# A change to a kernel

A Trainium2 kernel in Tile for eight cores. Each change is traced through the code before it is run; then its result is given, and at the end why.

## The inputs

From the reference program:

~~~python
D_MODEL = 1024
BATCH = 1
SEQ = 512
DEPTH = 1
CHUNK = 64
Q_BLOCK = 128
EPS = 1e-6
H_A = 4
DH_A = 64
W_A = H_A * 2 * DH_A
H_B = 8
DH_B = 64
W_B = H_B * DH_B
H_I = 4
D_I = 64
TOPK_MAX = 256
N_MEM = 256
H_X = 4
DH_X = D_MODEL // H_X
N_GROUPS = 4
EXP_PER_GROUP = 8
N_EXPERTS = N_GROUPS * EXP_PER_GROUP
TOP_K_INNER = 2
D_EXPERT = 512
MOE_BLOCK = 256
IN_WIDTHS = (H_A * 2 * DH_A, H_A * 2 * DH_A, H_A * 2 * DH_A, H_B * DH_B, DH_B, DH_B, H_I * D_I, D_I, H_I)
D_IN = sum(IN_WIDTHS)
IN_SPLITS = tuple(sum(IN_WIDTHS[:i + 1]) for i in range(len(IN_WIDTHS) - 1))
kernel_name = "hybrid_diff_dsa_hiermoe_block"
_drawn_inputs = setup_float32
def setup_float32(seed: int = 0) -> dict:
    key = jax.random.key(0)
    ks = jax.random.split(key, 32)
    def nrm(k, shape, scale):
        return jax.random.normal(k, shape, jnp.float32) * scale
    def gain(k, shape):
        return 1.0 + 0.02 * jax.random.normal(k, shape, jnp.float32)
    L, D = DEPTH, D_MODEL
    return {
        "x": nrm(ks[0], (BATCH, SEQ, D), 1.0),
        "mem": nrm(ks[1], (BATCH, N_MEM, D), 1.0),
        "mix_norm": gain(ks[2], (L, D)),
        "w_in": nrm(ks[3], (L, D, D_IN), D ** -0.5),
        "lam_q1": nrm(ks[4], (L, DH_A), 0.1),
        "lam_k1": nrm(ks[5], (L, DH_A), 0.1),
        "lam_q2": nrm(ks[6], (L, DH_A), 0.1),
        "lam_k2": nrm(ks[7], (L, DH_A), 0.1),
        "diff_subln": gain(ks[8], (L, 2 * DH_A)),
        "w_branch_a": nrm(ks[9], (L, W_A, D), W_A ** -0.5),
        "w_branch_b": nrm(ks[10], (L, W_B, D), W_B ** -0.5),
        "w_gate": nrm(ks[11], (L, D, 2 * D), D ** -0.5),
        "b_gate": nrm(ks[12], (L, 2 * D), 0.02),
        "w_out": nrm(ks[13], (L, D, D), D ** -0.5),
        "cross_norm": gain(ks[14], (L, D)),
        "mem_norm": gain(ks[15], (L, D)),
        "w_cq": nrm(ks[16], (L, D, D), D ** -0.5),
        "w_ckv": nrm(ks[17], (L, D, 2 * D), D ** -0.5),
        "w_co": nrm(ks[18], (L, D, D), D ** -0.5),
        "ffn_norm": gain(ks[19], (L, D)),
        "w_group": nrm(ks[20], (L, D, N_GROUPS), D ** -0.5),
        "b_group": nrm(ks[21], (L, N_GROUPS), 0.01),
        "w_router": nrm(ks[22], (L, D, N_EXPERTS), D ** -0.5),
        "b_router": nrm(ks[23], (L, N_EXPERTS), 0.01),
        "w1": nrm(ks[24], (L, N_EXPERTS, D, D_EXPERT), D ** -0.5),
        "w3": nrm(ks[25], (L, N_EXPERTS, D, D_EXPERT), D ** -0.5),
        "w2": nrm(ks[26], (L, N_EXPERTS, D_EXPERT, D), D_EXPERT ** -0.5),
        "final_norm": gain(ks[27], (D,)),
    }
def setup_float32(seed=0):
    import zlib
    import numpy as np
    out = dict(_drawn_inputs(seed))
    spreads = {}
    factors = {'lam_q2': 2.759,
     'b_gate': 4.429,
     'cross_norm': 6.169,
     'mem_norm': 8.0,
     'b_group': 56.736,
     'b_router': 33.808,
     'final_norm': 9.706,
     'ffn_norm': 8.0}
    for name, (base, spread) in spreads.items():
        noise = np.random.default_rng([zlib.crc32(name.encode()), seed]).standard_normal(out[name].shape)
        drawn = base * np.exp(spread * noise) if base else spread * noise
        out[name] = __import__('jax').numpy.asarray(drawn.astype(out[name].dtype))
    for name, factor in factors.items():
        out[name] = (out[name] * factor).astype(out[name].dtype)
    return out
def setup_inputs():
    return {k: jnp.asarray(v).astype(jnp.bfloat16) for k, v in setup_float32(0).items()}
~~~

## The kernel

This version passes the check below. Parts that the changes do not touch are left out, as marked.

~~~python
import numpy as np
from concourse import mybir
import concourse.bass as bass
from concourse.alu_op_type import AluOpType as A
BF = mybir.dt.bfloat16
F32 = mybir.dt.float32
F16 = mybir.dt.float16
AF = mybir.ActivationFunctionType
AX = mybir.AxisListType
GROUPS = [list(range(8))]
CORES = ("core_a", "core_b", "hbm")
NEG = -30000.0
def input_shard_spec():
    return {
        "w1": (None, CORES, None, None),
        "w3": (None, CORES, None, None),
        "w2": (None, CORES, None, None),
    }
def _tables():
# ... lines 20 to 26 left out
    onl = np.repeat((p < 64).astype(np.float32)[:, None], 128, 1)
# ... lines 28 to 30 left out
        for hf in range(2)
    ]
    c16 = np.concatenate(
        [eye] + [s.astype(np.float32) for s in sels] + [tri, onl, np.repeat(np.repeat(np.arange(1, 65), 2)[None], 128, 0)], 1
    ).astype(np.float16)
    tab = np.zeros((8, 128, 768 + 1280 + 256), np.float16)
    for c in range(8):
        h, par = c // 2, c % 2
        sl = 2.0 ** (-2.0 * (h + 1))
        off = 0
        for t, K in enumerate((256, 512)):
            chunk = 4 * t + par + 2 * (p // 64)
            tok = 64 * chunk + p % 64
            k = np.arange(K)
            b = -sl * np.abs(tok[:, None] - k[None]) + np.where(chunk[:, None] >= k[None] // 64, 0.0, NEG)
            tab[c, :, off : off + K] = b
            off += K
        sl = 2.0 ** (-(c + 1.0))
        for i in range(4):
            K = 128 * (i + 1)
            tok = 128 * i + p
            tab[c, :, off : off + K] = -sl * np.abs(tok[:, None] - np.arange(K)[None])
            off += K
        key = (p // 64)[:, None] * 256 + np.arange(256)[None]
        tab[c, :, off:] = np.where(key // 64 <= c, 0.0, NEG)
    return eye, c32, c16, tab
ENDS = {
    "eye": 99, "c16": 99, "c32": 99, "ones": 99, "identb": 99, "mhalf": 99, "vcol": 99, "wrt32": 10, "gfrow": 99,
    "brow": 99, "vrow": 4, "wrt": 8, "x_sb": 0, "xod": 7, "win": 4, "tab": 6, "lamv": 4, "subl": 4, "mem_sb": 4,
    "wkv": 4, "wkh": 4, "wkl": 4, "memT": 4, "wg": 6, "wa": 8, "wb": 8, "wo": 8, "xgh": 6, "xgl": 6, "rb": 6,
    "kiT": 1, "qi": 1, "rl0": 1, "rl1": 1, "isc": 6, "cur": 6, "srt": 6, "mn": 6, "eq": 6, "gt": 6, "on256": 6,
    "cum": 6, "cz2": 6, "mk": 6, "mka": 6, "kd": 4, "qd": 4, "vd": 4, "kbvs": 6, "kbva": 6, "kb2": 6, "qraw": 4, "gzp": 6, "vb": 6,
    "qb": 6, "yas": 7, "ybs": 7, "junk": 4, "sub32": 5, "kvs": 8, "kvh": 8, "kva": 9, "vva": 9, "gas0": 7, "gas1": 7, "gat0": 8,
    "gat1": 8, "yar": 8, "yac": 8, "xoT": 8, "pxo": 6, "wcq": 9, "wco": 9, "w1": 13, "w3": 13, "w2": 13, "ybr": 8, "ybc": 8,
    "h1": 9, "h2": 10, "h2r": 14, "gts": 10, "x2r": 13, "P": 13, "Pg": 13, "xe": 13, "ye": 13, "PgT": 13, "ysd": 13,
    "yrv": 14, "h3": 14, "hbt": 13, "qxs": 9, "pT": 9, "ma": 8, "y0": 5, "y1": 5, "ed00": 5, "ed01": 5, "ed10": 5,
    "ed11": 5, "eTd0": 5, "eTd1": 5, "ysq0": 5, "ysq1": 5, "qst": 6, "kbl": 6, "rmb": 8, "kvf": 8, "wz": 99, "gz0": 6, "gz1": 6,
}
TOP = {"yar", "gat0", "wrt", "xoT", "gfrow", "ones", "eye", "identb", "wa", "wb", "wo", "wcq", "wco", "kva", "vva", "w1", "w3", "w2", "c16", "c32", "wrt32"}
LIMIT = 212800
DOUBLE = {"sg"}
class Alloc:
    def __init__(self, pool):
        self.pool, self.phase, self.live, self.seen, self.top = pool, 0, [], {}, 0
    def tile(self, shape, dt, name, tag=None, end=None):
        key = tag or name
        sz = int(np.prod(shape[1:])) * (4 if dt == F32 else 2)
        sz = (sz + 31) // 32 * 32
        nb = 2 if key in DOUBLE else 1
        ent = self.seen.get(key)
        if ent is None or ent["end"] < self.phase:
            if end is None:
                end = ENDS.get(key, 99 if sz <= 256 else self.phase)
            assert end >= self.phase, name
            offs = []
            for _ in range(nb):
                busy = sorted((o, o + z) for o, z, e in self.live if e >= self.phase)
                if key in TOP:
                    off = LIMIT - sz
                    for a, b in sorted(busy, key=lambda t: -t[1]):
                        if b <= off:
                            break
                        off = min(off, a - sz)
                else:
                    off = 0 if sz <= 256 else 6144
                    for a, b in busy:
                        if a >= off + sz:
                            break
                        off = max(off, b)
                self.live.append((off, sz, end))
                offs.append(off)
                self.top = max(self.top, off + sz)
            ent = self.seen[key] = {"end": end, "offs": offs, "n": 0, "sz": sz}
        assert sz <= ent["sz"], name
        off = ent["offs"][ent["n"] % nb]
        ent["n"] += 1
        return self.pool.tile(shape, dt, name=name, tag=f"{key}_{off}_{self.phase}", offset=off)
def kernel(tc, ins, outs):
    nc = tc.nc
    V, S, G, T, SY = nc.vector, nc.scalar, nc.gpsimd, nc.tensor, nc.sync
# ... lines 111 to 122 left out
    sb = tc.sbuf_pool(name="sb", bufs=1)
    pp = tc.psum_pool(name="pp", bufs=8)
    with sb as sb, pp as pp, tc.manual_schedule():
        fp = wp = Alloc(sb)
        def ps_tile(dt=F32, name="ps"):
            return pp.tile([128, 512 if dt == F32 else 1024], dt, name=name, tag="ps")
# ... lines 129 to 131 left out
        for i in range(4):
            SY.dma_start(out=x_sb[:, i, :], in_=xr[:, i, :])
        eye = fp.tile([128, 128], F32, name="eye")
        S.dma_start(out=eye[:], in_=eye_d[:, :])
# ... lines 136 to 146 left out
        S.dma_start(out=vrow[0:8, :], in_=ins["mix_norm"][0].rearrange("(k p) -> k p", p=128))
        ident = eye[:]
        S.preload_act_table(AF.Exp)
        for j, nm in enumerate(["mem_norm", "cross_norm", "ffn_norm"]):
            S.dma_start(out=vrow[8 * j + 8 : 8 * j + 16, :], in_=ins[nm][0].rearrange("(k p) -> k p", p=128))
        S.dma_start(out=vrow[32:48, :], in_=ins["b_gate"][0].rearrange("(k p) -> k p", p=128))
        KBc, VBc, QI, KI, WI, QBc, QD, KD, VD = 0, 64, 128, 384, 448, 452, 516, 644, 772
        win = wp.tile([128, 8, 900], BF, name="win")
        def wslice(col, dst, n):
            SY.dma_start(
                out=win[:, :, dst : dst + n], in_=kp(w_in[0, :, col if not isinstance(col, int) else slice(col, col + n)])
            )
        for j in range(2):
            SY.dma_start(
# ... lines 161 to 163 left out
        tab = fp.tile([128, 2304], F16, name="tab")
        SY.dma_start(
# ... lines 166 to 170 left out
        SY.dma_start(out=tab[:, 0:2048], in_=tab_d[bass.ds(pid, 1), :, 0:2048].rearrange("a p f -> (a p) f"))
        c16 = fp.tile([128, 1024], F16, name="c16")
        SY.dma_start(out=c16[:], in_=c16_d[:, :])
# ... lines 174 to 177 left out
        SY.dma_start(out=c32[:], in_=c32_d[:, :])
        m1c, m2c, swp = [c32[:, 128 * j : 128 * j + 128] for j in range(3)]
        wkv = wp.tile([128, 8, 256], BF, name="wkv")
        for j in range(2):
            SY.dma_start(
# ... lines 183 to 185 left out
        SY.dma_start(out=mem_sb[:], in_=ins["mem"][0].rearrange("(i p) d -> p i d", p=128))
        def load_w(name, src, K, N, pieces=4, gate=None):
            t = wp.tile([128, K, N], BF, name=name)
            sr = kp(src)
            for j in range(pieces):
                n = K // pieces
                after(SY.dma_start(out=t[:, j * n : j * n + n, :], in_=sr[:, j * n : j * n + n, :]), gate)
            return t
        lamv = fp.tile([128, 4, 64], BF, name="lamv")
        for j, nm in enumerate(["lam_q1", "lam_k1", "lam_q2", "lam_k2"]):
# ... lines 196 to 206 left out
        identb = fp.tile([128, 128], BF, name="identb")
        V.tensor_copy(out=identb[:], in_=ident)
        vcol = fp.tile([128, 48], F32, name="vcol")
        gmix, gmem, gcr, gff, bg = vcol[:, 0:8], vcol[:, 8:16], vcol[:, 16:24], vcol[:, 24:32], vcol[:, 32:48]
        def rstd(ss, n, dim, name):
            r = fp.tile([128, n], F32, name=name)
            V.tensor_scalar(out=r[:], in0=ss, scalar1=1.0 / dim, scalar2=1e-6, op0=A.mult, op1=A.add)
            G.tensor_tensor(out=r[:], in0=r[:], in1=mhalf[:, 0:n], op=A.pow)
            return r
        junk = fp.tile([128, 2, 1024], BF, name="junk")
        ss = fp.tile([128, 8], F32, name="ss")
        for i in range(2):
            S.activation(out=junk[:, 0, :], in_=x_sb[:, i, :], func=AF.Square, accum_out=ss[:, i : i + 1])
        V.tensor_tensor_reduce(
# ... lines 221 to 226 left out
            op1=A.add,
            accum_out=ss[:, 2:3],
        )
        pst = [ps_tile(BF) for _ in range(4)]
        for i in range(4):
            for k in range(8):
                c0 = 512 * (k // 4) + 128 * i
                T.transpose(pst[k % 4][:, c0 : c0 + 128], x_sb[:, i, 128 * k : 128 * k + 128], identb[:])
        ps = ps_tile(BF)
        T.transpose(ps[:, 0:8], vrow[0:8, :], identb[0:8, 0:8])
        V.tensor_copy(out=vcol[:, 0:8], in_=ps[:, 0:8])
# ... lines 238 to 245 left out
        S.activation(out=junk[:, 0, :], in_=x_sb[:, 3, :], func=AF.Square, accum_out=ss[:, 3:4])
# ... lines 247 to 253 left out
        rs = rstd(ss[:, 0:4], 4, 1024, "rs")
        fp.phase = 1
        xo = [fp.tile([128, 8, 64], BF, name=f"xo{hl}", end=1) for hl in range(2)]
# ... lines 257 to 259 left out
        for k in range(8):
            for hl in range(2):
                for h in range(2):
                    for r, c in enumerate((KI, QBc)):
# ... lines 264 to 270 left out
        ps = ps_tile(BF)
        T.transpose(ps[:, 0:48], vrow[:], identb[0:48, 0:48])
        S.copy(out=vcol[:, 8:48], in_=ps[:, 8:48])
        cz = tab[:, 2048:2304]
        isc = fp.tile([128, 256], F32, name="isc")
        V.tensor_scalar(out=isc[:], in0=cz, scalar1=1e30, scalar2=None, op0=A.mult)
# ... lines 277 to 280 left out
        ps = ps_tile()
# ... lines 282 to 284 left out
        S.copy(out=qi[:], in_=ps[:, 0:128])
# ... lines 286 to 296 left out
        ps = ps_tile()
# ... lines 298 to 300 left out
        V.tensor_copy(out=wi[:], in_=ps[:, 0:4])
# ... lines 302 to 304 left out
        ps = ps_tile()
# ... lines 306 to 309 left out
        for r in range(2):
            rl = fp.tile([128, 512], F32, name=f"rl{r}")
            S.activation(out=rl[:], in_=psr[r][:], func=AF.Relu)
            for m in range(2):
                V.scalar_tensor_tensor(
# ... lines 315 to 319 left out
                    op1=A.add,
                )
        S.copy(out=rb[:], in_=ps[:])
        for kh in range(2):
            sl = slice(64 * kh, 64 * kh + 64)
            V.tensor_tensor(out=isc[sl, :], in0=isc[sl, :], in1=rb[sl, 256 * kh : 256 * kh + 256], op=A.mult)
        kbvs = fp.tile([128, 64], F32, name="kbvs")
        g_kb = V.tensor_tensor(out=kbvs[:], in0=pskb[:, 0:64], in1=rb[:, bass.ds(pid * 64, 64)], op=A.mult)
        kbva = fp.tile([128, 8, 64], F32, name="kbva")
        kctx = tc.collective(replica_groups=GROUPS, shared_outs=[kbva[:]], sems=1)
        kcc = kctx.__enter__()
        (krv,) = kcc.sems
        kinc = kcc.remote_dma_broadcast_einops(kbva[:], kbvs[:], remote_sem=krv, repeat="R p f -> S p R f")
        wkf = fp.tile([128, 8, 256], F32, name="wkf", end=4)
# ... lines 334 to 336 left out
        for j in range(2):
            sl = slice(4 * j, 4 * j + 4)
            G.tensor_tensor(
                out=wkf[:, sl, :], in0=wkv[:, sl, :], in1=gmem[:, sl].unsqueeze(2).to_broadcast([128, 4, 256]), op=A.mult
            )
        def wk_split(j):
            sl = slice(4 * j, 4 * j + 4)
            S.copy(out=wkh[:, sl, :], in_=wkf[:, sl, :])
            G.tensor_tensor(out=wkl[:, sl, :], in0=wkf[:, sl, :], in1=wkh[:, sl, :], op=A.subtract)
        wg = wp.tile([128, 8, 256], BF, name="wg")
        for a in range(2):
            after(
                SY.dma_start(
# ... lines 350 to 358 left out
        for r in range(2):
            SY.dma_start(out=xod[64 * r : 64 * r + 64, :], in_=ins["x"][0, bass.ds(pid * 64, 64), :])
        brow = fp.tile([128, 36], BF, name="brow")
        SY.dma_start(out=brow[:, 0:4], in_=ins["b_group"][0].partition_broadcast(128))
        SY.dma_start(out=brow[:, 4:36], in_=ins["b_router"][0].partition_broadcast(128))
        wrt = fp.tile([128, 8, 36], BF, name="wrt")
        SY.dma_start(out=wrt[:, :, 0:4], in_=kp(ins["w_group"][0]))
        SY.dma_start(out=wrt[:, :, 4:36], in_=kp(ins["w_router"][0]))
        gfrow = fp.tile([128, 2, 512], BF, name="gfrow")
        for r in range(2):
            for j, v in enumerate((ins["ffn_norm"][0, 512 * r : 512 * r + 512], ins["final_norm"][512 * r : 512 * r + 512])):
                SY.dma_start(out=gfrow[64 * r : 64 * r + 64, j, :], in_=v.partition_broadcast(64))
        wcq = load_w("wcq", ins["w_cq"][0], 8, 1024, gate=g_kb)
        fp.phase = 2
# ... lines 373 to 385 left out
        S.activation(out=cz2[:], in_=cz, func=AF.Identity, bias=negc[:])
        fp.phase = 3
# ... lines 388 to 390 left out
        for j in range(2):
            V.tensor_tensor_reduce(
# ... lines 393 to 398 left out
                op1=A.add,
                accum_out=ls[:, j : j + 1],
            )
        le = fp.tile([128, 2], F32, name="le")
        S.activation(out=le[:], in_=ls[:], func=AF.Exp)
        sub32 = fp.tile([128, 128], F32, name="sub32")
        S.activation(out=sub32[:], in_=subl[:], func=AF.Identity, scale=0.8)
# ... lines 406 to 411 left out
        ps = ps_tile()
        mm8(ps[:], wcol(KD, 128), lambda k, hl: xg[hl][:, k, :])
        kd = fp.tile([128, 512], F32, name="kd")
        S.copy(out=kd[:], in_=ps[:])
# ... lines 416 to 421 left out
        ps = ps_tile()
        mm8(ps[:, 0:256], wcol(QD, 128), lambda k, hl: own(xg[hl][:, k, :]))
        qd = fp.tile([128, 256], F32, name="qd")
        S.activation(out=qd[:], in_=ps[:, 0:256], func=AF.Identity, scale=0.125)
# ... lines 426 to 438 left out
        for kq in range(2):
            p_ = ps_tile(BF)
            for k in range(4):
                for i in range(2):
                    c0 = 256 * k + 128 * i
                    T.transpose(
                        p_[:, c0 : c0 + 128], mem_sb[:, i, 512 * kq + 128 * k : 512 * kq + 128 * k + 128], identb[:]
# ... lines 446 to 450 left out
        V.tensor_tensor(out=nlam[:], in0=le[:, 1:2], in1=le[:, 0:1], op=A.subtract)
        V.tensor_scalar(out=nlam[:], in0=nlam[:], scalar1=-0.2, scalar2=None, op0=A.add)
        qf = fp.tile([128, 512], F32, name="qf", end=4)
        qst = fp.tile([128, 512], F16, name="qst")
        qh2 = fp.tile([128, 512], F16, name="qh2", end=4)
        G.tensor_tensor(out=qf[64:128, :], in0=qraw[64:128, :], in1=rb[64:128, :], op=A.mult)
        g_exp = [None]
        def softmax_e(p_, K, name):
# ... lines 459 to 462 left out
            g_exp[0] = S.activation(out=e[:, 0:K], in_=p_[:, 0:K], func=AF.Exp, bias=nm[:], accum_out=s[:])
            return e, s
        dsc = []
        for t in range(2):
            K = 256 * (t + 1)
            pm = [ps_tile(), ps_tile()]
            for m in range(2):
                mr = slice(64 * m, 64 * m + 64)
# ... lines 471 to 477 left out
        S.activation(out=junk[:, 0, :], in_=mem_sb[:, 0, :], func=AF.Square, accum_out=ss[:, 5 : 6])
        S.activation(out=junk[:, 1, :], in_=mem_sb[:, 1, :], func=AF.Square, accum_out=ss[:, 6 : 7])
        fp.phase = 4
# ... lines 481 to 491 left out
        for t in range(2):
# ... lines 493 to 499 left out
            V.scalar_tensor_tensor(
                out=e0[:, 0:K], in0=e1[:, 0:K], scalar=rho[:], in1=e0[:, 0:K], op0=A.mult, op1=A.add
# ... lines 502 to 514 left out
        rm = rstd(ss[:, 5:7], 2, 1024, "rm")
        yas = fp.tile([128, 8, 2, 64], F16, name="yas")
        ybs = fp.tile([128, 8, 2, 64], F16, name="ybs")
        yst = []
        for t in range(2):
# ... lines 520 to 528 left out
            S.activation(out=ysq[:], in_=o_[:, 0:128], func=AF.Square, scale=r0[:], accum_out=yss[:])
            yst.append((o_, r0, yss))
        rounds(1)
        fp.phase = 5
        yrs = []
        for t in range(2):
            yr = rstd(yst[t][2][:], 1, 128, f"yr{t}")
# ... lines 536 to 546 left out
        kvh = fp.tile([128, 2, 256], F16, name="kvh")
        kvf = fp.tile([128, 256], F32, name="kvf", end=8)
# ... lines 549 to 555 left out
        S.copy(out=kvh[:, 0, :], in_=kvf[:])
        G.tensor_tensor(out=kvh[:, 1, :], in0=kvf[:], in1=kvh[:, 0, :], op=A.subtract)
        rmb = fp.tile([128, 256], F32, name="rmb")
        S.copy(out=rmb[:], in_=psk[:, 256:512])
        S.copy(out=kvs[:], in_=psk[:, 0:256])
        G.tensor_tensor(out=kvs[:], in0=kvs[:], in1=rmb[:], op=A.mult)
        gat0 = fp.tile([128, 8, 64], F32, name="gat0")
        yar = fp.tile([128, 8, 128], F16, name="yar")
        kcc.wait_inc(krv, kinc, acquire=[kbva[:]])
        kctx.__exit__(None, None, None)
        kva = fp.tile([128, 8, 256], F32, name="kva")
        vva = fp.tile([128, 8, 2, 256], F16, name="vva")
        kb2 = fp.tile([128, 512], F16, name="kb2")
        kbl = fp.tile([64, 512], F16, name="kbl")
# ... lines 570 to 574 left out
        ps = ps_tile()
# ... lines 576 to 589 left out
        for t in range(2):
# ... lines 591 to 601 left out
            yf = fp.tile([128, 128], F32, name=f"yf{t}", end=6)
# ... lines 603 to 606 left out
        fp.phase = 6
# ... lines 608 to 632 left out
        ps = ps_tile()
# ... lines 634 to 637 left out
        V.tensor_tensor(out=mn[:, 0:127], in0=ps[:, 126::-1], in1=srt[:, 0:127], op=A.min)
        V.tensor_tensor(out=mn[:, 127:128], in0=ps[:, 127:128], in1=srt[:, 127:128], op=A.max)
        tk = fp.tile([128, 1], F32, name="tk")
        V.tensor_reduce(out=tk[:], in_=mn[:], axis=AX.X, op=A.max)
# ... lines 642 to 644 left out
        V.tensor_scalar(
            out=gt[:], in0=isc[:], scalar1=tk[:], scalar2=0.0, op0=A.is_gt, op1=A.add, accum_out=cnt[:, 0:1]
        )
        V.tensor_scalar(
            out=eq[:], in0=isc[:], scalar1=tk[:], scalar2=0.0, op0=A.is_equal, op1=A.add, accum_out=cnt[:, 1:2]
        )
        psl = ps_tile()
        T.matmul(psl[:, 0:1], m1c, cnt[:, 0:1], start=True, stop=False)
        T.matmul(psl[:, 0:1], m2c, cnt[:, 1:2], start=False, stop=True)
        cum = fp.tile([128, 256], F32, name="cum")
        V.tensor_tensor_scan(out=cum[:], data0=on256[:], data1=eq[:], initial=0.0, op0=A.mult, op1=A.add)
        V.scalar_tensor_tensor(out=gt[:], in0=gt[:], scalar=-NEG, in1=cz2[:], op0=A.mult, op1=A.add)
        lim = fp.tile([128, 1], F32, name="lim")
        V.tensor_scalar(out=lim[:], in0=psl[:, 0:1], scalar1=-1.0, scalar2=128.0, op0=A.mult, op1=A.add)
        V.scalar_tensor_tensor(out=eq[:], in0=cum[:], scalar=lim[:], in1=eq[:], op0=A.is_le, op1=A.mult)
        mk = fp.tile([128, 256], F16, name="mk")
        V.scalar_tensor_tensor(out=mk[:], in0=eq[:], scalar=-NEG, in1=gt[:], op0=A.mult, op1=A.add)
        mka = fp.tile([128, 8, 256], F16, name="mka")
# ... lines 663 to 666 left out
        yar = fp.tile([128, 8, 128], F16, name="yar")
        kva = fp.tile([128, 8, 256], F32, name="kva")
        vva = fp.tile([128, 8, 2, 256], F16, name="vva")
        with tc.collective(
            replica_groups=GROUPS, shared_outs=[mka[:], yar[:], gat0[:], kva[:], vva[:]], sems=2
        ) as cc:
            rvm, rv = cc.sems
            incm = cc.remote_dma_broadcast_einops(mka[:], mk[:], remote_sem=rvm, repeat="R p f -> S p R f")
            inc = cc.remote_dma_broadcast_einops(kva[:], kvs[:], remote_sem=rv, repeat="R p f -> S p R f")
            inc += cc.remote_dma_broadcast_einops(
                vva[:].rearrange("p s a f -> p s (a f)"),
                kvh[:].rearrange("p a f -> p (a f)"),
                remote_sem=rv,
                repeat="R p f -> S p R f",
# ... lines 681 to 688 left out
            cc.wait_inc(rvm, incm, acquire=[mka[:]])
            inc += cc.remote_dma_broadcast_einops(
                yar[:], yas[:].rearrange("p s a t -> p s (a t)"), remote_sem=rv, rearrange="R p S f -> S p R f"
            )
            inc += cc.remote_dma_broadcast_einops(gat0[:], ga0[:], remote_sem=rv, rearrange="R p S f -> S p R f")
            cc.wait_inc(rv, inc, acquire=[yar[:], gat0[:], kva[:], vva[:]])
        wco = wp.tile([128, 8, 1024], BF, name="wco")
        def load_co(j0, j1, gate):
            after(SY.dma_start(out=wco[:, j0:j1, :], in_=kp(ins["w_co"][0])[:, j0:j1, :]), gate)
# ... lines 698 to 716 left out
        xoT = fp.tile([128, 8, 64], F32, name="xoT")
        pxo = ps_tile(BF)
        for k in range(8):
            T.transpose(pxo[:, 128 * k : 128 * k + 128], xod[:, 128 * k : 128 * k + 128], identb[:])
# ... lines 721 to 726 left out
        def sp_T(idx):
            n = 128 * sum(i + 1 for i in idx)
            p_ = ps_tile()
            eT = fp.tile([128, 512], F32, name=f"eTb{idx[0]}", end=6)
# ... lines 731 to 760 left out
        S.copy(out=xoT[:], in_=pxo[:].rearrange("p (k t) -> p k t", k=8)[:, :, 0:64])
        yac = fp.tile([128, 4, 128], F16, name="yac")
        V.tensor_copy(
            out=yac[:],
            in_=yar[:].rearrange("p (h q) f -> p h q f", q=2)[:, :, bass.ds(par, 1), :].rearrange(
# ... lines 766 to 772 left out
        fp.phase = 7
        scr = fp.tile([128, 1], F32, name="scr")
        ybr = fp.tile([128, 8, 128], F16, name="ybr")
        gat1 = fp.tile([128, 8, 64], F32, name="gat1")
        with tc.collective(replica_groups=GROUPS, shared_outs=[ybr[:], gat1[:]], sems=2) as cc:
            rv, rv1 = cc.sems
            inc = cc.remote_dma_broadcast_einops(
                ybr[:], ybs[:].rearrange("p s a t -> p s (a t)"), remote_sem=rv, rearrange="R p S f -> S p R f"
            )
            load_co(2, 3, G.memset(scr[:], 0.0))
            cc.wait_inc(rv, inc, acquire=[ybr[:]])
            inc1 = cc.remote_dma_broadcast_einops(gat1[:], ga1[:], remote_sem=rv1, rearrange="R p S f -> S p R f")
            cc.wait_inc(rv1, inc1, acquire=[gat1[:]])
        fp.phase = 8
        PC = ((0, 2), (2, 5), (5, 8))
        def wmm(W, K, act, kfirst=0, oc=PC):
            tl = [ps_tile() for _ in oc]
            where = [(j, ct - c0) for j, (c0, c1) in enumerate(oc) for ct in range(c0, c1)]
# ... lines 791 to 794 left out
            for n, (k, ct, hl) in enumerate(mms):
# ... lines 796 to 808 left out
        def splits(name, halves):
            tl = []
            for j, (c0, c1) in enumerate(PC):
                src = halves(j)
                h = fp.tile([128, c1 - c0, 64], F16, name=f"{name}h{j}", end=fp.phase)
                l = fp.tile([128, c1 - c0, 64], F16, name=f"{name}l{j}", end=fp.phase)
# ... lines 815 to 818 left out
        ybc = fp.tile([128, 4, 128], F16, name="ybc")
        for r in range(2):
            g_y = V.tensor_copy(
                out=ybc[64 * r : 64 * r + 64, :, :], in_=ybr[64 * r : 64 * r + 64, r::2, :]
            )
        pa = wmm(wa, 4, lambda k, hl: yac[:, k, 64 * hl : 64 * hl + 64])
        ma = fp.tile([128, 8, 64], F32, name="ma")
        for j in range(3):
            V.scalar_tensor_tensor(
                out=hv(ma, j), in0=hv(gat0, j), scalar=1.0, in1=pv(pa, j), op0=A.add, op1=A.mult
            )
        wrt32 = fp.tile([128, 8, 36], F32, name="wrt32")
        S.copy(out=wrt32[:], in_=wrt[:])
        pb = wmm(wb, 4, lambda k, hl: ybc[:, k, 64 * hl : 64 * hl + 64])
        load_co(3, 5, g_y)
        load_co(5, 8, g_y)
        w1 = wp.tile([128, 4, 8, 512], BF, name="w1")
        w3 = wp.tile([128, 4, 8, 512], BF, name="w3")
        def load_e(e, which, gate):
            for t_, nm in which:
                sr = kp(ins[nm][0, e])
                n = 4 if nm != "w2" else 2
                for j in range(2):
                    after(SY.dma_start(out=t_[:, e, n * j : n * j + n, :], in_=sr[:, n * j : n * j + n, :]), gate)
        for e in range(3):
            load_e(e, ((w1, "w1"), (w3, "w3")), g_y)
        after(SY.dma_start(out=w1[:, 3, 0:4, :], in_=kp(ins["w1"][0, 3])[:, 0:4, :]), g_y)
        mgd = fp.tile([128, 8, 64], F32, name="mgd")
        def merged(j):
            V.scalar_tensor_tensor(
                out=hv(mgd, j), in0=hv(gat1, j), scalar=1.0, in1=pv(pb, j), op0=A.add, op1=A.mult
            )
            V.tensor_tensor(out=hv(mgd, j), in0=hv(mgd, j), in1=hv(ma, j), op=A.add)
            return hv(mgd, j)
        ph = wmm(wo, 8, splits("mg", merged), 5)
        h1 = fp.tile([128, 8, 64], F32, name="h1")
        hg = fp.tile([128, 8, 64], F32, name="hg")
        def normed(j):
            V.scalar_tensor_tensor(
                out=hv(h1, j), in0=pv(ph, j), scalar=0.5, in1=hv(xoT, j), op0=A.mult, op1=A.add
            )
            V.tensor_tensor(
                out=hv(hg, j),
                in0=hv(h1, j),
# ... lines 863 to 866 left out
        pq = wmm(wcq, 8, splits("hg", normed), 5, ((0, 4), (4, 8)))
        sq = fp.tile([128, 8, 64], F32, name="sq")
        S.activation(out=sq[:], in_=h1[:], func=AF.Square)
        sd = fp.tile([128, 2, 64], F32, name="sd")
        V.tensor_reduce(out=sd[:, 0, :], in_=sq[:].rearrange("p k t -> p t k"), axis=AX.X, op=A.add)
        V.tensor_copy(out=sd[:, 1, :], in_=sd[:, 0, :])
        p_ = ps_tile()
        T.matmul(p_[:, 0:1], sd[:].rearrange("p a t -> p (a t)"), ones[:, 0:1], start=True, stop=True)
        fp.phase = 9
        qxs = fp.tile([128, 8, 64], F32, name="qxs")
        S.copy(out=qxs[:, 0:4, :], in_=pv(pq, 0, ((0, 4), (4, 8))))
        V.tensor_copy(out=qxs[:, 4:8, :], in_=pv(pq, 1, ((0, 4), (4, 8))))
        r1 = rstd(p_[:, 0:1], 1, 1024, "r1")
        rq = fp.tile([128, 1], F32, name="rq")
        V.tensor_scalar(out=rq[:], in0=r1[:], scalar1=0.0625, scalar2=None, op0=A.mult)
        pT = fp.tile([128, 2, 2, 2, 128], F16, name="pT")
        cs = []
        for a in range(2):
            ps = ps_tile()
            for kk in range(2):
                for r in range(2):
                    ct = 2 * (2 * a + r) + kk
                    T.matmul(
                        ps[64 * r : 64 * r + 64, 0:256], qxs[:, ct, :], kva[:, ct, 0:256], start=kk == 0, stop=kk == 1
# ... lines 891 to 894 left out
        for a in range(2):
# ... lines 896 to 899 left out
            e = fp.tile([128, 256], F32, name=f"ex{a}", end=9)
            s = fp.tile([128, 1], F32, name=f"sx{a}")
            S.activation(out=e[:], in_=ps[:, 0:256], func=AF.Exp, bias=nm[:], scale=rq[:], accum_out=s[:])
# ... lines 903 to 907 left out
        for a in range(2):
# ... lines 909 to 912 left out
            pa_ = [pT[:, a, hl].rearrange("p m t -> p (m t)") for hl in range(2)]
# ... lines 914 to 916 left out
        where = [(j, ct - c0) for j, (c0, c1) in enumerate(PC) for ct in range(c0, c1)]
        for ct in range(8):
            hd = ct // 2
            for mt in range(2):
                for vh, ph_ in ((0, 0), (0, 1), (1, 0)):
                    T.matmul(
                        po[where[ct][0]][:, 64 * where[ct][1] : 64 * where[ct][1] + 64],
                        vva[:, ct, vh, 128 * mt : 128 * mt + 128],
                        pT[:, hd // 2, ph_, mt, 64 * (hd % 2) : 64 * (hd % 2) + 64],
                        start=mt + vh + ph_ == 0,
                        stop=mt == 1 and vh == 1,
                    )
        pc = wmm(wco, 8, splits("ox", lambda j: pv(po, j)), 5)
        h2 = fp.tile([128, 8, 64], F32, name="h2")
        hgd = fp.tile([128, 8, 64], F32, name="hgd", end=10)
        def hgd_piece(j):
            V.tensor_tensor(
                out=hv(hgd, j),
                in0=hv(h2, j),
                in1=gff[:, PC[j][0] : PC[j][1]].unsqueeze(2).to_broadcast([128, PC[j][1] - PC[j][0], 64]),
                op=A.mult,
            )
        for j in range(3):
            V.tensor_tensor(out=hv(h2, j), in0=pv(pc, j), in1=hv(h1, j), op=A.add)
            if j < 2:
                hgd_piece(j)
        fp.phase = 10
        ph2 = [ps_tile(), ps_tile()]
        for ct in (0, 4, 1, 5, 2, 6, 3, 7):
            hb, q = ct // 4, ct % 4
            T.transpose(
                ph2[q // 2][64 * hb : 64 * hb + 64, 128 * (q % 2) : 128 * (q % 2) + 128], h2[:, ct, :], ident
            )
        hgd_piece(2)
        x2s = fp.tile([128, 512], BF, name="x2s")
        hq = fp.tile([128, 512], F32, name="hq")
        hs = fp.tile([128, 2], F32, name="hs")
        for h in range(2):
            sl, sr = slice(256 * h, 256 * h + 256), slice(256 - 256 * h, 512 - 256 * h)
            S.activation(out=hq[:, sl], in_=ph2[h][:, 0:256], func=AF.Square, accum_out=hs[:, h : h + 1])
            V.tensor_tensor(out=x2s[:, sr], in0=ph2[1 - h][:, 0:256], in1=gfrow[:, 0, sr], op=A.mult)
        x2r = fp.tile([128, 8, 512], BF, name="x2r")
        gtr = fp.tile([128, 8, 33], F32, name="gtr", end=11)
        mmr = fp.tile([128, 8, 32], F16, name="mmr", end=13)
        cctx = tc.collective(replica_groups=GROUPS, shared_outs=[x2r[:], mmr[:], gtr[:]], sems=2)
        cc = cctx.__enter__()
        rv, rvg = cc.sems
        inc = cc.remote_dma_broadcast_einops(x2r[:], x2s[:], remote_sem=rv, repeat="R p f -> S p R f")
        h2r = fp.tile([128, 512], F32, name="h2r")
        pr2 = ps_tile()
        plg = ps_tile()
        def logits(k0, k1):
            for k in range(k0, k1):
                for r in range(2):
                    T.matmul(
                        plg[64 * r : 64 * r + 64, 0:36], hgd[:, k, :], wrt32[:, k, :], start=k == 0, stop=k == 7
                    )
        logits(0, 5)
        for h in range(2):
            T.matmul(pr2[:, 0:1], m1c, hs[:, h : h + 1], start=h == 0, stop=h == 1)
        r2 = rstd(pr2[:, 0:1], 1, 1024, "r2")
        logits(5, 8)
        lg = fp.tile([128, 36], F32, name="lg")
        V.scalar_tensor_tensor(out=lg[:], in0=plg[:, 0:36], scalar=r2[:], in1=brow[:], op0=A.mult, op1=A.add)
        ngm = fp.tile([128, 1], F32, name="ngm")
        V.tensor_reduce(out=ngm[:], in_=lg[:, 0:4], axis=AX.X, op=A.max, negate=True)
        ge = fp.tile([128, 4], F32, name="ge")
        gsum = fp.tile([128, 1], F32, name="gsum")
        S.activation(out=ge[:], in_=lg[:, 0:4], func=AF.Exp, bias=ngm[:], accum_out=gsum[:])
        ohm = fp.tile([128, 4], F32, name="ohm")
        V.tensor_scalar(out=ohm[:], in0=lg[:, 0:4], scalar1=ngm[:], scalar2=0.0, op0=A.add, op1=A.is_lt)
        elm = fp.tile([128, 32], F32, name="elm")
        V.scalar_tensor_tensor(
            out=elm[:].rearrange("p (g e) -> p g e", g=4),
            in0=ohm[:].unsqueeze(2).to_broadcast([128, 4, 8]),
            scalar=-1e30,
            in1=lg[:, 4:36].rearrange("p (g e) -> p g e", g=4),
            op0=A.mult,
            op1=A.add,
        )
        t8 = fp.tile([128, 8], F32, name="t8")
        V.max(out=t8[:], in_=elm[:])
        mms = fp.tile([128, 32], F16, name="mms")
        V.tensor_scalar(out=mms[:], in0=elm[:], scalar1=t8[:, 1:2], scalar2=None, op0=A.is_ge)
        inc += cc.remote_dma_broadcast_einops(mmr[:], mms[:], remote_sem=rv, repeat="R p f -> S p R f")
        g_x2 = G.memset(scr[:], 0.0)
        after(SY.dma_start(out=w1[:, 3, 4:8, :], in_=kp(ins["w1"][0, 3])[:, 4:8, :]), g_x2)
        nt1 = fp.tile([128, 1], F32, name="nt1")
        V.tensor_scalar(out=nt1[:], in0=t8[:, 0:1], scalar1=-1.0, scalar2=None, op0=A.mult)
        ew = fp.tile([128, 32], F32, name="ew")
        S.activation(out=ew[:], in_=elm[:], func=AF.Exp, bias=nt1[:])
        den = fp.tile([128, 1], F32, name="den")
        V.scalar_tensor_tensor(
            out=ew[:], in0=elm[:], scalar=t8[:, 1:2], in1=ew[:], op0=A.is_ge, op1=A.mult, accum_out=den[:]
        )
        V.tensor_tensor(out=den[:], in0=den[:], in1=gsum[:], op=A.mult)
        V.reciprocal(out=den[:], in_=den[:])
        gts = fp.tile([128, 33], F32, name="gts")
        S.copy(out=gts[:, 32:33], in_=r2[:])
        V.tensor_scalar(out=gts[:, 0:32], in0=ew[:], scalar1=den[:], scalar2=None, op0=A.mult)
        incg = cc.remote_dma_broadcast_einops(gtr[:], gts[:], remote_sem=rvg, repeat="R p f -> S p R f")
        cc.wait_inc(rv, inc, acquire=[x2r[:], mmr[:]])
        cc.wait_inc(rvg, incg, acquire=[gtr[:]])
        cctx.__exit__(None, None, None)
        for h in range(2):
            S.copy(out=h2r[:, 256 * h : 256 * h + 256], in_=ph2[h][:, 0:256])
        S.preload_act_table(AF.Silu)
        warm(12)
        fp.phase = 11
        own4 = bass.ds(pid * 4, 4)
        ps = ps_tile()
        pf = ps[:, 0:32].rearrange("p (s e) -> p s e", e=4)
        T.matmul(pf, tri, mmr[:, :, own4], start=True, stop=False)
        for j in range(1, 8):
            T.matmul(pf[:, j:8, :], onl, mmr[:, 0 : 8 - j, own4], start=False, stop=j == 7)
        pos = fp.tile([128, 8, 4], F16, name="pos")
        g_x = V.tensor_tensor(out=pos[:], in0=pf, in1=mmr[:, :, own4], op=A.mult)
        w2 = wp.tile([128, 4, 4, 1024], BF, name="w2")
        for e in (0, 1):
            load_e(e, ((w2, "w2"),), g_x)
        load_e(3, ((w3, "w3"),), g_x)
        for e in (2, 3):
            load_e(e, ((w2, "w2"),), g_x)
        gl = fp.tile([128, 8, 4], F32, name="gl")
        r2h = fp.tile([128, 8], BF, name="r2h")
        V.tensor_scalar(out=pos[:], in0=pos[:], scalar1=128.0, scalar2=None, op0=A.add)
        P = fp.tile([128, 8, 2, 64, 2], BF, name="P")
        Pg = fp.tile([128, 8, 2, 64, 2], BF, name="Pg")
        rbs = fp.tile([128, 256], F32, name="rbs", end=13)
        xe = fp.tile([128, 8, 256], BF, name="xe")
        fp.phase = 12
        hbt = fp.tile([128, 4, 4, 64], BF, name="hbt")
        ye = fp.tile([128, 2, 1024], BF, name="ye")
        PgT = fp.tile([128, 2, 8, 64], BF, name="PgT")
        ysd = [fp.tile([128, 8, 256], BF, name=f"ysd{h}", end=13) for h in range(2)]
        cmax = fp.tile([128, 1], F32, name="cmax")
        cint = fp.tile([128, 1], mybir.dt.int32, name="cint")
        iot2 = iot.rearrange("p (c e) -> p c e", e=2)
        def expert_round(first):
            for half in range(2):
                sl = slice(4 * half, 4 * half + 4)
                for pr in range(2):
                    V.tensor_tensor(
                        out=P[:, sl, pr],
                        in0=iot2.unsqueeze(1).to_broadcast([128, 4, 64, 2]),
                        in1=pos[:, sl, 2 * pr : 2 * pr + 2].unsqueeze(2).to_broadcast([128, 4, 64, 2]),
                        op=A.is_equal,
                    )
            if first:
                warm(5)
            for kq in range(4):
                pg = [ps_tile(), ps_tile()]
                for s in range(8):
                    for hb in range(2):
                        T.matmul(
                            pg[hb][:, 0:256],
                            x2r[64 * hb : 64 * hb + 64, s, 128 * kq : 128 * kq + 128],
                            P[64 * hb : 64 * hb + 64, s].rearrange("p a c e -> p (a c e)"),
                            start=s == 0,
                            stop=s == 7,
                        )
                if kq == 0 and first:
                    V.tensor_copy(out=gl[:], in_=gtr[:, :, own4])
                    V.tensor_copy(out=r2h[:], in_=gtr[:, :, 32])
                    V.tensor_tensor(out=r2h[64:128, :], in0=gtr[64:128, :, 32], in1=r2h[64:128, :], op=A.subtract)
                if kq == 0:
                    prb = ps_tile()
                    for s in range(8):
                        T.matmul(
                            prb[:, 0:256],
                            r2h[:, s : s + 1].to_broadcast([128, 128]),
                            P[:, s].rearrange("p a c e -> p (a c e)"),
# ... lines 1089 to 1091 left out
                    S.copy(out=rbs[:], in_=prb[:, 0:256])
                for hb in range(2):
                    V.tensor_tensor(out=xe[:, kq + 4 * hb, :], in0=pg[hb][:, 0:256], in1=rbs[:], op=A.mult)
            if first:
                pcn = ps_tile()
                for s in range(8):
                    T.matmul(pcn[:, 0:32], onl, mmr[:, s, :], start=s == 0, stop=s == 7)
                V.tensor_reduce(out=cmax[:], in_=pcn[:, 0:32], axis=AX.X, op=A.max)
                V.tensor_copy(out=cint[:], in_=cmax[:])
            for pr in range(2):
                G.tensor_tensor(
                    out=Pg[:, :, pr],
                    in0=P[:, :, pr],
# ... lines 1105 to 1107 left out
            def pgt():
                for pr in range(2):
                    ps = ps_tile(BF)
                    for s in range(8):
                        for r in range(2):
                            T.transpose(
                                ps[64 * r : 64 * r + 64, 64 * s : 64 * s + 64],
                                Pg[0:64, s, pr, :, r],
                                identb[0:64, 0:64],
                            )
                    V.tensor_copy(out=PgT[:, pr].rearrange("p s t -> p (s t)"), in_=ps[:, 0:512])
            for pr in range(2):
                for r in range(2):
                    e = 2 * pr + r
                    ps = ps_tile()
                    for wi_, W in enumerate((w1, w3)):
                        for ft in range(4):
                            c0 = 256 * wi_ + 64 * ft
                            for k in (0, 4, 1, 5, 2, 6, 3, 7):
                                T.matmul(
                                    ps[:, c0 : c0 + 64],
                                    W[:, e, k, 128 * ft : 128 * ft + 128],
                                    xe[:, k, 128 * pr + r : 128 * pr + 128 : 2],
# ... lines 1131 to 1135 left out
                    V.tensor_tensor(
                        out=hbt[:, e].rearrange("p f c -> p (f c)"), in0=sg[:], in1=ps[:, 256:512], op=A.mult
# ... lines 1138 to 1140 left out
                for c0, n in ((0, 512), (512, 512)) if pr == 0 else ((0, 256), (512, 256), (256, 256), (768, 256)):
                    ps = ps_tile()
                    for ft in range(4):
                        for r in range(2):
                            e = 2 * pr + r
                            T.matmul(
                                ps[64 * r : 64 * r + 64, 0:n],
                                hbt[:, e, ft, :],
                                w2[:, e, ft, c0 : c0 + n],
                                start=ft == 0,
                                stop=ft == 3,
                            )
                    (S.copy if c0 >= 512 else V.tensor_copy)(out=ye[:, pr, c0 : c0 + n], in_=ps[:, 0:n])
            for h in range(2):
                for s in range(0, 8, 2):
                    ps = ps_tile()
                    for q in range(2):
                        for pr in range(2):
                            for dh in range(2):
                                c0 = 512 * dh + 256 * h
                                T.matmul(
                                    ps[64 * dh : 64 * dh + 64, 256 * q : 256 * q + 256],
                                    PgT[:, pr, s + q, :],
                                    ye[:, pr, c0 : c0 + 256],
                                    start=pr == 0,
                                    stop=pr == 1,
                                )
                    dst = ysd[h][:, s : s + 2, :].rearrange("p s f -> p (s f)")
                    if not first:
                        V.tensor_tensor(out=dst, in0=ps[:], in1=dst, op=A.add)
                    elif s % 4:
                        S.copy(out=dst, in_=ps[:])
                    else:
                        V.tensor_copy(out=dst, in_=ps[:])
        expert_round(True)
# ... lines 1176 to 1182 stand in the diff
                cc.remote_dma_broadcast_einops(yrv[h][:], ysd[h][:], remote_sem=cc.sems[h], rearrange="R p S f -> S p R f")
                for h in range(2)
# ... lines 1185 to 1190 stand in the diff
            with tc.For_i(1, 8, 1):
                V.tensor_scalar(out=pos[:], in0=pos[:], scalar1=-64.0, scalar2=None, op0=A.add)
                expert_round(False)
            with tc.collective(replica_groups=GROUPS, shared_outs=[y[:] for y in yrx], sems=1) as cc:
                inc = 0
                for h in range(2):
                    inc += cc.remote_dma_broadcast_einops(
# ... lines 1198 to 1241 stand in the diff
~~~

## The check

Each version is built for the chip and then run in the instruction-level simulator with its race detector on. The run must end, and the outputs must be finite and agree with the reference within bounds. A version can fail by a data race, a semaphore race, a deadlock, NaN or inf, wrong values, a read of memory that it has not written, or a refusal by the build. The simulator fills memory that was never written with NaN and refuses most reads of bytes that still belong to an earlier tile. Tile gives a tile its slot at its first write; tiles of one tag take their slots in the order in which the code first writes them, while other ready work may be reordered; a deadlock over slots is found when the kernel is built.

## Change 1, to the kernel above

~~~diff
--- before.py
+++ after.py
@@ -1176,7 +1176,6 @@
         fp.phase = 13
         yrv = [fp.tile([128, 8, 256], BF, name=f"yrv{h}", end=14) for h in range(2)]
         yrx = [fp.tile([128, 8, 256], BF, name=f"yrx{h}", end=14) for h in range(2)]
-        most = nc.values_load(cint[0:1, 0:1], min_val=0, max_val=512)
         warm(5)
         with tc.collective(replica_groups=GROUPS, shared_outs=[y[:] for y in yrv], sems=2) as cc:
             incs = [
@@ -1185,6 +1184,45 @@
             ]
             for h in range(2):
                 cc.wait_inc(cc.sems[h], incs[h], acquire=[yrv[h][:]])
+        fp.phase = 14
+        h3 = fp.tile([128, 512], F32, name="h3")
+        hsq = fp.tile([128, 512], F32, name="hsq")
+        hss = fp.tile([128, 2], F32, name="hss")
+        fo = [fp.tile([128, 256], BF, name=f"fo{h}", end=14) for h in range(2)]
+        fin = [fp.tile([128, 8, 256], BF, name=f"fin{h}", end=14) for h in range(2)]
+        halves = [slice(0, 256), slice(256, 512)]
+        def total(y, base):
+            for h, sl in enumerate(halves):
+                ps = ps_tile()
+                for s in range(8):
+                    T.matmul(ps[:, 0:256], identb[:], y[h][:, s, :], start=s == 0, stop=s == 7)
+                V.tensor_tensor(out=h3[:, sl], in0=ps[:, 0:256], in1=base[:, sl], op=A.add)
+                S.activation(out=hsq[:, sl], in_=h3[:, sl], func=AF.Square, accum_out=hss[:, h : h + 1])
+        def finish(name):
+            ps = ps_tile()
+            for h in range(2):
+                T.matmul(ps[:, 0:1], m1c, hss[:, h : h + 1], start=h == 0, stop=h == 1)
+            r3 = rstd(ps[:, 0:1], 1, 1024, name)
+            for h, sl in enumerate(halves):
+                V.scalar_tensor_tensor(
+                    out=fo[h][:], in0=h3[:, sl], scalar=r3[:], in1=gfrow[:, 1, sl], op0=A.mult, op1=A.mult
+                )
+            with tc.collective(replica_groups=GROUPS, shared_outs=[f[:] for f in fin], sems=2) as cc:
+                incs = [
+                    cc.remote_dma_broadcast_einops(fin[h][:], fo[h][:], remote_sem=cc.sems[h], repeat="R p f -> S p R f")
+                    for h in range(2)
+                ]
+                for h in range(2):
+                    cc.wait_inc(cc.sems[h], incs[h], acquire=[fin[h][:]])
+            for h, sl in enumerate(halves):
+                for r in range(2):
+                    (SY if r else S).dma_start(
+                        out=out[0].rearrange("(s t) (r f) -> r t s f", t=64, r=2)[r][:, :, sl],
+                        in_=fin[h][64 * r : 64 * r + 64, :, :],
+                    )
+        total(yrv, h2r)
+        finish("r3")
+        most = nc.values_load(cint[0:1, 0:1], min_val=0, max_val=512)
         with tc.If(most > 0):
             for h in range(2):
                 V.memset(ysd[h][:], 0.0)
@@ -1198,44 +1236,5 @@
                         yrx[h][:], ysd[h][:], remote_sem=cc.sems[0], rearrange="R p S f -> S p R f"
                     )
                 cc.wait_inc(cc.sems[0], inc, acquire=[y[:] for y in yrx])
-            for h in range(2):
-                sl = slice(256 * h, 256 * h + 256)
-                ps = ps_tile()
-                for s in range(8):
-                    T.matmul(ps[:, 0:256], identb[:], yrx[h][:, s, :], start=s == 0, stop=s == 7)
-                V.tensor_tensor(out=h2r[:, sl], in0=ps[:, 0:256], in1=h2r[:, sl], op=A.add)
-        fp.phase = 14
-        h3 = fp.tile([128, 512], F32, name="h3")
-        hsq = fp.tile([128, 512], F32, name="hsq")
-        hss = fp.tile([128, 2], F32, name="hss")
-        for h in range(2):
-            sl = slice(256 * h, 256 * h + 256)
-            ps = ps_tile()
-            for s in range(8):
-                T.matmul(ps[:, 0:256], identb[:], yrv[h][:, s, :], start=s == 0, stop=s == 7)
-            V.tensor_tensor(out=h3[:, sl], in0=ps[:, 0:256], in1=h2r[:, sl], op=A.add)
-            S.activation(out=hsq[:, sl], in_=h3[:, sl], func=AF.Square, accum_out=hss[:, h : h + 1])
-        ps = ps_tile()
-        for h in range(2):
-            T.matmul(ps[:, 0:1], m1c, hss[:, h : h + 1], start=h == 0, stop=h == 1)
-        r3 = rstd(ps[:, 0:1], 1, 1024, "r3")
-        fo = [fp.tile([128, 256], BF, name=f"fo{h}", end=14) for h in range(2)]
-        fin = [fp.tile([128, 8, 256], BF, name=f"fin{h}", end=14) for h in range(2)]
-        for h in range(2):
-            sl = slice(256 * h, 256 * h + 256)
-            V.scalar_tensor_tensor(
-                out=fo[h][:], in0=h3[:, sl], scalar=r3[:], in1=gfrow[:, 1, sl], op0=A.mult, op1=A.mult
-            )
-        with tc.collective(replica_groups=GROUPS, shared_outs=[f[:] for f in fin], sems=2) as cc:
-            incs = [
-                cc.remote_dma_broadcast_einops(fin[h][:], fo[h][:], remote_sem=cc.sems[h], repeat="R p f -> S p R f")
-                for h in range(2)
-            ]
-            for h in range(2):
-                cc.wait_inc(cc.sems[h], incs[h], acquire=[fin[h][:]])
-        for h in range(2):
-            for r in range(2):
-                (SY if r else S).dma_start(
-                    out=out[0].rearrange("(s t) (r f) -> r t s f", t=64, r=2)[r][:, :, 256 * h : 256 * h + 256],
-                    in_=fin[h][64 * r : 64 * r + 64, :, :],
-                )
+            total(yrx, h3)
+            finish("r3x")
~~~

### Trace

1. Hunks in order.
   - Hunk 1 (line 1179) removes `most = nc.values_load(...)` from before the `yrv` collective.
   - Hunk 2 sets `fp.phase = 14` before the `If`. It allocates `h3`, `hsq`, `hss`, `fo0/1`, `fin0/1` there, defines `total` and `finish`, calls `total(yrv, h2r)` and `finish("r3")`, then loads `most` and enters the `If`. It touches the SBUF offsets given by `Alloc`, PSUM tag `ps`, two semaphores per `finish` and DRAM `out`.
   - Hunk 3 removes the addition into `h2r` inside the `If` and the old tail. It puts `total(yrx, h3)` and `finish("r3x")` at the end of the `If`.

2. Move of `values_load`. `cint` is written by `V.tensor_copy(out=cint[:], in_=cmax[:])` in `expert_round(True)`. It is 4 bytes, so `Alloc` gives it 32 bytes and end 99. Nothing writes it again, since the writer stands under `if first:`. The later load reads the same value. `most` comes from `mmr`, which every core receives by the broadcast, so all cores take the same branch and collectives in the branch are matched. Closed by `if first:`.

3. Is the branch taken? `cmax` is the largest count over 32 experts of `onl`-weighted `mmr` sums. Each token marks at least one expert, so the printed lines give a count above zero and `most > 0` holds. In any case the branch is traced when the kernel is built, so its accesses count for slots either way.

4. Arithmetic of the new order. The first `total(yrv, h2r)` gives h3 = Σyrv + h2r. The second gives h3 = Σyrx + h3, in place and element by element with one SBUF and one PSUM input, which the Trainium skill allows for VectorE (at most one PSUM tensor input). This equals the old h2r + Σyrx + Σyrv apart from fp32 rounding. `ysd` is cleared by `V.memset` before the rounds, so `yrx` carries only the rest. Closed.

5. Operands of `finish`. `T.matmul(ps[:, 0:1], m1c, hss[:, h : h + 1], ...)` has h=0 start and h=1 stop, one group in one bank. `r3` and `r3x` are separate 32-byte tiles. `fo` is fully written before each broadcast, and `fin` before each read through `acquire`. In `total`, each bank takes 8 matmuls of 256 columns (1 KiB of 2 KiB). These are the old shapes. Legality is closed.

6. `out` is written twice, by the same slices through the same engines (`S` for r=0, `SY` for r=1). The skill says DMAs on one queue are not ordered by it; the order must come from semaphores. Tile records WAW and inserts them. The second broadcast into `fin` is a separate collective naming `fin` in `shared_outs`, after the first DMA reads. How entry to that collective orders other cores is not printed, so this point stays open.

7. Effect of the earlier `fp.phase = 14`. Question: do tiles still used in the `If` have lifetimes that reach 14? `ENDS` gives `"P": 13, "Pg": 13, "xe": 13, "ye": 13, "PgT": 13, "ysd": 13, "x2r": 13, "hbt": 13`, and `"w1": 13, "w3": 13, "w2": 13`; `rbs` has `end=13`. `expert_round(False)` now runs after the phase-14 allocations, and writes or reads every one of these through the old handles: `out=P[:, sl, pr]`, `x2r[64 * hb : ...]`, `W[:, e, k, ...]`, `out=dst` into `ysd`. Before the change the phase became 14 only after the `If`.

8. What the allocator does at phase 14. `busy` keeps only `e >= self.phase`, so all end-13 tiles count as free. Among the requests at 14 are h3 2048 B, hsq 2048 B, fo 2 × 512 B and fin 2 × 4096 B: 13312 B for these. None of these names is in `TOP`, so each takes the lowest gap from 6144 up. Kept as busy in that region are `h2r` (2048), `yrv` and `yrx` (4 × 4096), and end-99 items.

9. Could all of them still miss the end-13 bytes? Exact offsets depend on left-out lines, but first-fit bounds the answer.
   - `P` is 8·2·64·2·2 = 4096 B, allocated at phase 11, not in `TOP`, at some offset p. If h3, hsq and fo miss it, then p..p+4096 is an open gap at phase 14, so `fin0` lands at p or lower.
   - To miss every end-13 tile, `fin0` needs a 4096 B gap that is also free at phase 13. After first-fit of `yrv0`, `yrv1`, `yrx0`, `yrx1` (each 4096 B) no such gap remains below `yrx1`. So all four would have to lie below `fin0`, and hence below p.
   - That means 16384 B in four gaps below p that were unusable for `P` at phase 11. A tile that was busy at 11 and free at 13 could have blocked them, but the only printed such tile allocated by then is `gtr` (8·33·4 = 1056 B, end 11), while `sg` comes later. One 1056 B tile cannot block four disjoint 4096 B gaps, so `P` would have taken one of them.
   - Hence at least one of h3, hsq, fo, fin overlaps an end-13 tile.

10. Does the space limit matter? The phase-14 sum lies in space considered free and no assert on `LIMIT` stands in `tile`. No refusal for space follows. `sg`, allocated anew in the `If`, would have the same kind of overlap; its line is left out.

11. What the overlap does. `Alloc` returns a tile at a fixed `offset` under a new tag, so h3, fin and the others are new tiles over the bytes of an old one. Tile gives a new tile its slot at its first write, once the overlapping tile has been released, and a release depends on all accessors of that tile. For `P`, `x2r`, `xe` and the rest the last accessors are inside the `If`.

12. The cycle. The new tile's first write, in `total(yrv, h2r)` or `finish("r3")`, stands before the `If` and waits for the release. The release waits for the `If` body. The `If` is one unit, traced after those writes under `tc.manual_schedule()`, and its last lines `total(yrx, h3)` and `finish("r3x")` need h3, hss, fo and fin. So the `If` waits for the first write of the new tile and that write waits for the `If`. Nothing breaks this circle.

13. Alternative symptom: if the new tile were granted the bytes early, `expert_round(False)` would read `x2r`, weights or other end-13 bytes through a dead handle, a refused read. By the release rule in step 11 the slot is not granted early, so the slot cycle comes first.

14. Remaining place: removal of the `h2r` update. `h2r` is now only read, by `total(yrv, h2r)`, and has end 14. `gfrow`, `identb` and `c32` have end 99. These close.

15. Weighing. The arithmetic, operands, counts and branch agreement hold. The open cross-core reuse of `fin` is only possible. The lifetime fault is met on every schedule: phase-14 tiles are laid over end-13 tiles whose last use is in the later `If`. The forecast is a deadlock over slots, found at build, with a refused read of another tile's bytes as the lesser possibility.

Verdict before the run: it deadlocks (chance of passing: 5 in 100).

### Result

The version deadlocked.

~~~text
concourse.bass_interp.DeadlockException: Deadlock detected!
Tile h3_2508 (needed by I-2524, InstTensorTensor from kernel.py::1199) is waiting for a slot of tag 'h3_6144_14' of pool 'sb' (bufs=1); live tiles on the bytes of that tag's free slots: hbt_1921, rbs_1919.
If tiles on the same bytes must be live at the same time, give one of them other bytes, for example with offset= or a larger ring window.
Core 0, ins I-2525, InstActivation from kernel.py::1200 deadlocked waiting for instruction I-2524, InstTensorTensor from kernel.py::1199 to complete in instruction I-2525
Core 0, ins I-2535, InstTensorTensor from kernel.py::1199 deadlocked waiting for instruction I-2524, InstTensorTensor from kernel.py::1199 to start in instruction I-2535
Core 0, ins I-2536, InstActivation from kernel.py::1200 deadlocked waiting for instruction I-2535, InstTensorTensor from kernel.py::1199 to complete in instruction I-2536
Core 0, ins I-2536, InstActivation from kernel.py::1200 deadlocked waiting for instruction I-2525, InstActivation from kernel.py::1200 to start in instruction I-2536
Core 0, ins I-2538, InstMatmult from kernel.py::1204 deadlocked waiting for instruction I-2525, InstActivation from kernel.py::1200 to complete in instruction I-2538
Core 0, ins I-2539, InstMatmult from kernel.py::1204 deadlocked waiting for instruction I-2536, InstActivation from kernel.py::1200 to complete in instruction I-2539
Core 0, ins I-2539, InstMatmult from kernel.py::1204 deadlocked waiting for instruction I-2538, InstMatmult from kernel.py::1204 to start in instruction I-2539
Core 0, ins I-2541, InstTensorScalarPtr from kernel.py::213 deadlocked waiting for instruction I-2539, InstMatmult from kernel.py::1204 to complete in instruction I-2541
Core 0, ins I-2541, InstTensorScalarPtr from kernel.py::213 deadlocked waiting for instruction I-2535, InstTensorTensor from kernel.py::1199 to start in instruction I-2541
Core 0, ins I-2542, InstTensorTensor from kernels/tile_own_a0
~~~

## Trying a fix

Steps 7 to 12 found this. The message's `h3_6144_14` is `h3` at offset 6144, phase 14, over live `hbt_1921` and `rbs_1919`, both end 13. Keeping phase 13 through the `If` supplies disjoint bytes, also for `fin`, `fo`, `hsq` and any `sg`.

~~~diff
--- before.py
+++ after.py
@@ -1185,5 +1185,4 @@
             for h in range(2):
                 cc.wait_inc(cc.sems[h], incs[h], acquire=[yrv[h][:]])
-        fp.phase = 14
         h3 = fp.tile([128, 512], F32, name="h3")
         hsq = fp.tile([128, 512], F32, name="hsq")
~~~

At phase 13 the allocator counts every end-13 tile as busy, so the 13312 new bytes lie beside them, and the `If` meets no later phase. The printed tiles live there sum to about 155 KB and the weights of earlier phases have ended, so gaps should remain under 212800. Still open are the second write of `out` and the second use of `fin` inside the branch. Tile's dependencies and the collective's entry probably order both, so a pass is likely. Chance of passing: 77 in 100.

The patched version was refused by the build.

~~~text
(Matmult: I-1799)Source Kernel "test_kernel:timed_kernel"File "kernel.py",line 947 [INTERNAL_ERROR] [NCC_IBIR151] PSUM partition on transpose matrix multiplication outputs must be 0, got partition 64 instead! - Please open a support ticket at https:/issues/new. You may also be able to obtain more information using the 'XLA_IR_DEBUG' and 'XLA_HLO_DEBUG' environment variables.
~~~

### A second try, on top of the first

The slot cycle is gone: the message names no tile waiting for a slot. It is now a refusal, NCC_IBIR151, at line 947, which the change did not edit: a transpose's output starts at PSUM partition 64, not 0. The transposes into `ph2[q // 2][64 * hb : 64 * hb + 64, ...]` start there for `ct` 4 to 7. The starting kernel has the same lines and passes, so why the refusal shows only now is not settled by the message. A repair can supply the same [64, 128] product without transpose mode: `h2[:, ct, :]` as stationary operand against `ident` gives it in fp32. `pgt` has the same form with `64 * r`. There an fp32 bank holds its 8 × 64 = 512 columns, and `V.tensor_copy` casts to `PgT`.

~~~diff
--- before.py
+++ after.py
@@ -945,6 +945,10 @@
         for ct in (0, 4, 1, 5, 2, 6, 3, 7):
             hb, q = ct // 4, ct % 4
-            T.transpose(
-                ph2[q // 2][64 * hb : 64 * hb + 64, 128 * (q % 2) : 128 * (q % 2) + 128], h2[:, ct, :], ident
+            T.matmul(
+                ph2[q // 2][64 * hb : 64 * hb + 64, 128 * (q % 2) : 128 * (q % 2) + 128],
+                h2[:, ct, :],
+                ident,
+                start=True,
+                stop=True,
             )
         hgd_piece(2)
@@ -1108,11 +1112,13 @@
             def pgt():
                 for pr in range(2):
-                    ps = ps_tile(BF)
+                    ps = ps_tile()
                     for s in range(8):
                         for r in range(2):
-                            T.transpose(
+                            T.matmul(
                                 ps[64 * r : 64 * r + 64, 64 * s : 64 * s + 64],
                                 Pg[0:64, s, pr, :, r],
                                 identb[0:64, 0:64],
+                                start=True,
+                                stop=True,
                             )
                     V.tensor_copy(out=PgT[:, pr].rearrange("p s t -> p (s t)"), in_=ps[:, 0:512])
~~~

Plain matmuls already write partitions 64 to 127 elsewhere in the kernel, so the named refusal should go. Each product is one finished group, so a later `start=True` in the bank clears only written-bits and no sum is lost. The identity keeps values apart from fp32 pass rounding. The risk is that the refusal accompanies another fault in the new tail, since the same transpose built before, or that a left-out transpose has the same form. Both weigh heavily. Chance of passing: 55 in 100.

The patched version passed the check.

The run confirms that both stops are gone and that the race detector accepts the second use of `fin`; the patched version was not run on a chip. Phase 13 through the `If` cures the slot fault and gives up nothing of the change. Ends of 14 for the reused tiles would be another place. The refusal names only the `ph2` transpose. The `pgt` edit was tested only together with it, so it is not shown to be needed. Why the starting kernel builds with those transposes stays unsettled.

## Why change 1 failed

The deciding rule comes from the message and from `Alloc`: tiles on the same bytes cannot be live together, and `Alloc` keeps bytes busy only while `e >= self.phase`. Here the first write of `h3` waits for the last uses of `hbt` and `rbs` inside the later `If`, while that `If` is ordered after the write and reads `h3`. So as long as tiles that are first written before an old tile's last use, with that use ordered after the write, are still being placed, its end must keep its bytes busy, also where that use stands inside a later `If`. In the old order phase 14 began after the `If`, which protected these bytes.

The second fault is a refusal by the build, stated in its message: it wants the output of the transpose named, the one into `ph2`, to start at PSUM partition 0. A plain matmul against an identity gives the same values, apart from possible fp32 rounding in the `ph2` product, and the passing run shows that the build accepts it at partition 64. The change edited no transpose, and the runs do not show what kept the refusal away from the starting kernel.

On a chip. The build stops while the instructions are being ordered, so no program exists and nothing reaches a chip.

The trace in hindsight. Steps 7, 8, 11 and 12 decided it. Step 9 argued from the printed lines only that some phase-14 tile overlaps some end-13 tile; it did not name the pair, which the message gives as `h3` over `hbt` and `rbs`. Step 8's total of 13312 B recounts correctly (2048 + 2048 + 1024 + 8192). Step 13's doubt is settled: the slot was not granted early. The open point in step 6, on `fin` and its second collective, is settled for the check: the patched version leaves the two `finish` calls as they are and passes with the race detector on. The trace did not look at the transposes into partition 64, which the change left alone and the build refused after the first try.

To carry over. When code that reuses a kernel's tiles comes to stand after a hand-set phase advance, compare every tile it touches with its declared end: an allocator that frees bytes by phase can place a new tile over one still needed later.
